# A change to a kernel

A Trainium2 kernel in raw Bass. Each change is traced through the code before it is run; then its result is given, and at the end why.

## The inputs

From the reference program:

~~~python
D_MODEL = 1024
BATCH = 1
SEQ = 512
DEPTH = 1
DEC_BATCH = 1
DEC_SEQ = 1024
PAST_LEN = 128
GRID_W = 64
HEAD_DIM = 64
N_Q_HEADS = 8
N_KV_HEADS = 2
Q_PER_KV = N_Q_HEADS // N_KV_HEADS
ATTN_WIDTH = N_Q_HEADS * HEAD_DIM
KV_WIDTH = N_KV_HEADS * HEAD_DIM
POOL_WINDOWS = (2, 4, 8, 16)
N_POOL_GROUPS = len(POOL_WINDOWS)
POOL_WIDTH = D_MODEL - ATTN_WIDTH
POOL_GROUP_DIM = POOL_WIDTH // N_POOL_GROUPS
MIX_WIDTH = ATTN_WIDTH + POOL_WIDTH
IN_WIDTH = ATTN_WIDTH + 2 * KV_WIDTH + POOL_WIDTH
D_FF = 4 * D_MODEL
Q_BLOCK = 128
ROPE_THETA = 10000.0
EPS = 1e-6
kernel_name = "hymba_attn_pool_encoder"
_drawn_inputs = setup_inputs
def setup_inputs(seed: int = 0) -> dict:
    key = jax.random.key(seed)
    ks = jax.random.split(key, 13)
    f32 = jnp.float32
    def nrm(k, shape, scale):
        return jax.random.normal(k, shape, f32) * scale
    return {
        "x_prompt": nrm(ks[0], (BATCH, SEQ, D_MODEL), 1.0),
        "x_sample": nrm(ks[1], (DEC_BATCH, DEC_SEQ, D_MODEL), 1.0),
        "norm1_g": 1.0 + nrm(ks[2], (DEPTH, D_MODEL), 0.05),
        "w_in": nrm(ks[3], (DEPTH, D_MODEL, IN_WIDTH), D_MODEL ** -0.5),
        "q_norm_g": 1.0 + nrm(ks[4], (DEPTH, HEAD_DIM), 0.05),
        "k_norm_g": 1.0 + nrm(ks[5], (DEPTH, HEAD_DIM), 0.05),
        "w_pool": nrm(ks[6], (DEPTH, N_POOL_GROUPS, POOL_GROUP_DIM, POOL_GROUP_DIM), POOL_GROUP_DIM ** -0.5),
        "pool_scale": 1.0 + nrm(ks[7], (DEPTH, POOL_WIDTH), 0.1),
        "w_out": nrm(ks[8], (DEPTH, MIX_WIDTH, D_MODEL), MIX_WIDTH ** -0.5),
        "norm2_g": 1.0 + nrm(ks[9], (DEPTH, D_MODEL), 0.05),
        "w_up": nrm(ks[10], (DEPTH, D_MODEL, D_FF), D_MODEL ** -0.5),
        "w_down": nrm(ks[11], (DEPTH, D_FF, D_MODEL), D_FF ** -0.5),
    }
def setup_inputs(seed=0):
    import zlib
    import numpy as np
    out = dict(_drawn_inputs(seed))
    spreads = {}
    factors = {'q_norm_g': 8.0, 'k_norm_g': 8.0}
    for name, (base, spread) in spreads.items():
        noise = np.random.default_rng([zlib.crc32(name.encode()), seed]).standard_normal(out[name].shape)
        drawn = base * np.exp(spread * noise) if base else spread * noise
        out[name] = __import__('jax').numpy.asarray(drawn.astype(out[name].dtype))
    for name, factor in factors.items():
        out[name] = (out[name] * factor).astype(out[name].dtype)
    return out
~~~

## The kernel

This version passes the check below. Parts that the changes do not touch are left out, as marked.

~~~python
from contextlib import ExitStack
import numpy as np
import concourse.bass as bass
from concourse import mybir
ALU = mybir.AluOpType
ACT = mybir.ActivationFunctionType
AX = mybir.AxisListType
F32 = mybir.dt.float32
F32R = mybir.dt.float32r
P = 128
D = 1024
KT = D // P
HEAD = 64
NQ, NKV = 8, 2
NQK = NQ + NKV
ATT = NQ * HEAD
QKW = NQK * HEAD
QKVW = ATT + 2 * NKV * HEAD
GROUPS = 4
WINDOWS = (2, 4, 8, 16)
INW = QKVW + GROUPS * P
SEQ_P, SEQ_S = 512, 1024
T = SEQ_P + SEQ_S
TT = T // P
NB = T // 512
FF = 4 * D
FC = 256
# ... lines 28 to 33 stand in the diff
GRID_W = 64
SEQS = ((0, SEQ_P), (SEQ_P, SEQ_S))
UP0 = (0, SEQ_P + 2 * PAD)
UPW = T + 4 * PAD
def hybrid_layer(nc, x, g1, w_in, gqk, w_pool, pool_scale, w_out, g2, w_up, w_down,
                 ident_d, rope_d, edge_d, y):
    with ExitStack() as ctx:
        def sem(name):
            return ctx.enter_context(nc.semaphore(name))
        def at(name, off, shape, dt=F32):
            return nc.alloc_sbuf_tensor_at(name, [P] + shape, dt, offset=BASE + off)
        BASE = 640
        ident = at("ident", 0, [P])
        edge = at("edge", 512, [GROUPS, 2 * PAD])
        pscale = at("pscale", 768, [GROUPS])
# ... lines 49 to 52 left out
        mexp = at("mexp", 992, [NQK])
        nmax = at("nmax", 1056, [2, 4])
        rsum = at("rsum", 1088, [2, 4])
        rinv = at("rinv", 1120, [2, 4])
        msx = at("msx", 1152, [1])
# ... lines 58 to 64 stand in the diff
        h2hi = at("h2hi", X, [KT, T], F32R)
# ... lines 66 to 72 stand in the diff
        junk = at("junk", X + 18944, [D])
# ... lines 74 to 79 stand in the diff
        wilo = at("wilo", S + 40960, [KT, INW], F32R)
        hThi = at("hThi", S + 81920, [2, KT, 256], F32R)
        hTlo = at("hTlo", S + 81920 + 16384, [2, KT, 256], F32R)
        W = S + 114688
        xin = at("xin", W, [2, D])
        xs = at("xs", W + 8192, [D])
        qk = at("qk", W + 12288, [NQK, HEAD])
        qksq = at("qksq", W + 14848, [NQK, HEAD])
        KA = at("KA", S, [NKV, T], F32R)
        KB = at("KB", S + 12288, [NKV, T], F32R)
        prob = at("prob", S + 24576, [2, 4, SEQ_S])
        pThi = at("pThi", S + 57344, [2, 512], F32R)
        pTlo = at("pTlo", S + 61440, [2, 512], F32R)
# ... lines 93 to 95 left out
        sw = at("sw", S + 75776, [2, SEQ_S + 2 * PAD])
# ... lines 97 to 99 left out
        dhi = at("dhi", S + 90368, [2, 512], F32R)
        dlo = at("dlo", S + 94464, [2, 512], F32R)
        woraw = at("woraw", S + 98560, [KT, D])
        h2lo = at("h2lo", R, [KT, T], F32R)
        R2 = R + 49152
        wohi = at("wohi", R2, [KT, D], F32R)
        wolo = at("wolo", R2 + 32768, [KT, D], F32R)
        C = R2 + 65536
# ... lines 108 to 110 left out
        g2b = at("g2b", C + 20480, [D])
# ... lines 112 to 120 left out
        wdraw = at("wdraw", C + 49152, [FT, D])
        relu = at("relu", C + 57344, [512])
        hsq = at("hsq", C + 59392, [512])
# ... lines 124 to 137 stand in the diff
        ssx_done = sem("ssx_done")
        msx_done = sem("msx_done")
# ... lines 140 to 158 left out
        rope_done = sem("rope_done")
        qkT_done = sem("qkT_done")
# ... lines 161 to 170 stand in the diff
        s_done = sem("s_done")
        max_done = sem("max_done")
        exp_done = sem("exp_done")
        inv_done = sem("inv_done")
        norm_done = sem("norm_done")
        pT_done = sem("pT_done")
        pT_hi = sem("pT_hi")
        pT_lo = sem("pT_lo")
        pv_done = sem("pv_done")
# ... lines 180 to 182 left out
        wp_hi = sem("wp_hi")
        wp_lo = sem("wp_lo")
# ... lines 185 to 191 stand in the diff
        g2_in = sem("g2_in")
        x2_in = [sem(f"x2_in{i}") for i in range(2)]
# ... lines 194 to 205 left out
        y_in = [sem(f"y_in{b}") for b in range(NB)]
# ... lines 207 to 218 left out
        acc_done = sem("acc_done")
# ... lines 220 to 226 stand in the diff
                self.nkt = self.len // P
                self.jobs = [(qb, half) for qb in range(self.nk) for half in range(2)]
# ... lines 229 to 242 stand in the diff
            pair, idx = pair + (idx + ahead) // s.per, (idx + ahead) % s.per
            if isinstance(pair, int) and pair >= NQ // 2:
                if s.n == 1:
                    return None
# ... lines 247 to 252 stand in the diff
        def _(sp):
# ... lines 254 to 257 left out
            sp.dma_start(gqkb[:], gqk.partition_broadcast(P)).then_inc(const_in, 16)
# ... lines 259 to 268 stand in the diff
                sp.wait_ge(xs_done, t - 1)
# ... lines 270 to 277 left out
            with sp.Fori(2, TT // 2) as h:
# ... lines 279 to 282 left out
            load_rope(TT - 1, 1)
# ... lines 284 to 289 stand in the diff
            sp.dma_start(g2b[:], g2.partition_broadcast(P)).then_inc(g2_in, 16)
            sp.wait_ge(wo_hi, KT)
            sp.wait_ge(wo_lo, KT)
# ... lines 293 to 295 left out
            with sp.Fori(0, TT // 2 - 1) as h:
# ... lines 297 to 327 left out
            sp.wait_ge(y_out, 16 * NB)
        @block.tensor
        def _(pe):
# ... lines 331 to 334 left out
            def transpose_x(t):
                pe.wait_ge(xs_done, t + 1)
                pe.wait_ge(hT_lo, t)
                for k in range(KT):
                    mm = pe.transpose(psw[:, k * P:(k + 1) * P], xs[:, k * P:(k + 1) * P], ident[:])
                mm.then_inc(xT_done, 1)
            def project_qkv(t, i):
                buf, tok = i // 2, (i % 2) * P
                pe.wait_ge(hT_lo, t + 1)
                pe.wait_ge(qk_copied, t)
# ... lines 345 to 350 stand in the diff
            def project_u(p, buf):
                pe.wait_ge(u_saved, p)
                for g in range(GROUPS):
                    c0 = QKVW + g * P
                    for k in range(KT):
                        mm = three(ps[:, 4 + g // 2, (g % 2) * 256:(g % 2) * 256 + 256],
                                   wihi[:, k, c0:c0 + P], wilo[:, k, c0:c0 + P],
# ... lines 358 to 375 left out
                        transpose_qk(t, i)
# ... lines 377 to 398 stand in the diff
                                   start=False, stop=True)
                mm.then_inc(s_done, 1)
            def transpose_p(s, pair, idx, kt):
                if kt == 0:
                    pe.wait_ge(norm_done, 4 * s.job(pair, idx) + 4)
                for qt in range(4):
                    mm = pe.transpose(ps[:, 4 + kt % 2, qt * P:(qt + 1) * P],
                                      prob[:, idx % 2, qt, kt * P:(kt + 1) * P], ident[:])
                mm.then_inc(pT_done, 1)
            def values(s, pair, idx, kt):
                pe.wait_ge(pT_lo, s.tile(pair, idx, kt) + 1)
                if kt == 0:
                    pe.wait_ge(vg_done, NQ // 2 * s.n + pair + 1)
                out = ps[:, 6 + idx % 2]
                pe.matmul(out, Vg[:, kt], pThi[:, kt % 2], start=(kt == 0), stop=False)
                pe.matmul(out, Vg[:, kt], pTlo[:, kt % 2], start=False, stop=(kt == s.nkt - 1)
                          ).then_inc(pv_done, 1)
            def attend_pair(s, pair):
# ... lines 417 to 432 stand in the diff
                attend_pair(s, NQ // 2 - 1)
            pe.wait_ge(wp_lo, 1)
            for m in range(GROUPS * NB):
# ... lines 436 to 442 stand in the diff
                pe.wait_ge(c_lo, t + 1)
                if not isinstance(t, int) or t >= 2:
                    pe.wait_ge(x2_done, t - 1)
                for h in range(2):
                    for k in range(KT):
                        mm = three(ps[:, 2 * i + h], chi[:, i, k], clo[:, i, k],
# ... lines 449 to 451 left out
            def transpose_x2(t):
                pe.wait_ge(xs2_done, t + 1)
                pe.wait_ge(h2_lo, t)
                for k in range(KT):
# ... lines 456 to 462 stand in the diff
                for i in range(2):
# ... lines 464 to 481 left out
            def down_block(c, b):
                pe.wait_ge(hid_lo_done, (c * NB + b + 1) * FT)
# ... lines 484 to 508 left out
        def _(act):
            def copy(out, in_, **kw):
                return act.activation(out, in_, ACT.Copy, **kw)
            def square_x(t, i):
# ... lines 513 to 515 left out
                act.activation(junk[:], xin[:, i], ACT.Square, accum_out=ssx[:]).then_inc(ssx_done, 1)
            def split_hT(t, i):
                act.wait_ge(xT_done, t + 1)
# ... lines 519 to 526 stand in the diff
            split_wi(1)
# ... lines 528 to 533 left out
            def project_block(n, last):
                for i in range(4):
# ... lines 536 to 538 left out
                    copy(qk[:].rearrange("p h d -> p (h d)"), psw[:, 1024:1024 + QKW]).then_inc(qk_copied, 1)
                    copy(V[:, bass.ds(t, 1), :, 0:HEAD].rearrange("p a v d -> p (a v) d"),
                         ps[:, 3, P:2 * P].rearrange("p (v d) -> p v d", v=NKV)).then_inc(v_hi, 1)
# ... lines 542 to 549 left out
                    if i % 2:
                        p = n * 2 + i // 2
                        act.wait_ge(u_done, p + 1)
                        copy(up[:, :, bass.ds(p * 256 + PAD + 2 * PAD * ((n + 1) // 2), 256)],
                             psw[:, 2048:3072].rearrange("p (g c) -> p g c", g=GROUPS)).then_inc(u_saved, 1)
                        for tt in (t - 1, t):
                            act.wait_ge(qkT_done, tt + 1)
                            copy(QT[:, :, bass.ds(tt * P, P)],
                                 psw[:, 3072:3072 + 5 * P].rearrange("p (j c) -> p j c", j=5)
                                 ).then_inc(qkT_saved, 1)
# ... lines 560 to 611 stand in the diff
                    act.wait_ge(pv_done, s.tile(pair, idx, s.nkt - 1) + 1)
                    act.wait_ge(o_saved, j)
# ... lines 614 to 621 stand in the diff
                attend_pair(s, NQ // 2 - 1)
# ... lines 623 to 647 stand in the diff
                copy(chi[:, i], concat[:, :, bass.ds(t * P, P)]).then_inc(c_hi, 1)
            def square_x2(t, i):
# ... lines 650 to 652 left out
                act.activation(psw[:, 3072:4096], x2in[:, i], ACT.Square, accum_out=ssx[:]).then_inc(ss2_done, 1)
            def split_h2(t):
                act.wait_ge(xT2_done, t + 1)
                copy(h2hi[:, :, bass.ds(t * P, P)], psw[:, 2048:3072].rearrange("p (k c) -> p k c", k=KT)
                     ).then_inc(h2_hi, 1)
            def split_wu(c):
# ... lines 659 to 665 stand in the diff
            square_x2(0, 0)
            split_wu(0)
            with act.Fori(0, TT // 2 - 1) as h2:
# ... lines 669 to 676 left out
            def hidden(c, b):
                for f in range(FT):
# ... lines 679 to 682 left out
                    act.activation(relu[:], ps[:, 6 + f], ACT.Relu).then_inc(relu_done, 1)
                    act.wait_ge(relu_done, n + 1)
                    act.activation(hid_hi[:, b, f], relu[:], ACT.Square).then_inc(hid_hi_done, 1)
            def mlp_chunk(c, last):
# ... lines 687 to 689 left out
                copy(wdhi[:], wdraw[:]).then_inc(wd_hi, 1)
# ... lines 691 to 698 left out
        def _(dve):
            def minus(out, a, b):
                return dve.tensor_tensor(out, a, b.bitcast(F32), ALU.subtract)
            def scale_x(t, i):
                dve.wait_ge(rsx_done, t + 1)
                dve.wait_ge(xT_done, t)
                dve.scalar_tensor_tensor(xs[:], xin[:, i], rsx[:, 0:1], g1b[:], ALU.mult, ALU.mult
                                         ).then_inc(xs_done, 1)
            def split_hT(t, i):
                dve.wait_ge(hT_hi, t + 1)
                c0 = (i % 2) * P
                minus(hTlo[:, i // 2, :, c0:c0 + P], psw[:, 0:D].rearrange("p (k c) -> p k c", k=KT),
# ... lines 711 to 717 stand in the diff
            scale_x(1, 1)
# ... lines 719 to 726 left out
            def project_block(n, last):
                for i in range(4):
# ... lines 729 to 735 left out
                    dve.tensor_reduce(ssqk[:], qksq[:], AX.X, ALU.add).then_inc(qk_summed, 1)
# ... lines 737 to 745 left out
                    dve.tensor_tensor(qn[:], qn[:], gqkb[:], ALU.mult).then_inc(qg_done, 1)
# ... lines 747 to 750 left out
                    dve.tensor_tensor(r, qn[:], rope[:, i % 2, 0].unsqueeze(1).to_broadcast([P, NQK, HEAD]),
                                      ALU.mult).then_inc(cos_done, 1)
                    dve.wait_ge(cos_done, t + 1)
                    dve.wait_ge(sin_done, t + 1)
                    dve.tensor_tensor(r, r, qsin[:], ALU.add).then_inc(rope_done, 1)
# ... lines 756 to 774 stand in the diff
                c0 = s.start + qb * 512
# ... lines 776 to 808 stand in the diff
                    a = half * 64
                    c0 = s.start + qb * 512
# ... lines 811 to 821 stand in the diff
                attend_pair(s, NQ // 2 - 1)
# ... lines 823 to 835 stand in the diff
            def residual(t, i):
                dve.wait_ge(out_done, t + 1)
                dve.wait_ge(x2_in[i], 16 * (t // 2) + 16)
                dve.tensor_tensor(x2in[:, i], x2in[:, i], psw[:, i * 1024:(i + 1) * 1024], ALU.add
# ... lines 840 to 849 left out
            def split_wu(c):
                dve.wait_ge(wu_hi, c + 1)
                minus(wulo[:], wuraw[:], wuhi[:]).then_inc(wu_lo, 1)
            split_c(0, 0)
            split_c(1, 1)
            dve.wait_ge(g2_scaled, 1)
# ... lines 856 to 869 left out
            def hidden(c, b):
                for f in range(FT):
# ... lines 872 to 874 left out
                    dve.tensor_tensor(hsq[:], relu[:], relu[:], ALU.mult).then_inc(sq_done, 1)
                    dve.wait_ge(sq_done, n + 1)
                    dve.wait_ge(hid_hi_done, n + 1)
                    minus(hid_lo[:, b, f], hsq[:], hid_hi[:, b, f]).then_inc(hid_lo_done, 1)
            def accumulate(c, b):
                dve.wait_ge(y_in[b], 16)
                for t in range(4 * b, 4 * b + 4):
                    dve.wait_ge(down_done, c * TT + t + 1)
                    r = (t % 3) * 1024
                    dve.tensor_tensor(yacc[:, t], yacc[:, t], psw[:, r:r + 1024], ALU.add).then_inc(acc_done, 1)
            def mlp_chunk(c, last):
                hidden(c, 0)
                dve.wait_ge(wd_hi, c + 1)
                minus(wdlo[:], wdraw[:], wdhi[:]).then_inc(wd_lo, 1)
# ... lines 889 to 899 left out
        def _(pool):
# ... lines 901 to 903 left out
            pool.memset(up[:], 0.0).then_inc(pads, 1)
            pool.wait_ge(mexp_set, 1)
            def rsqrt_mean(out, tmp, total, eps, started, done, n):
                pool.tensor_tensor(tmp, total, eps, ALU.add).then_inc(started, 1)
                pool.wait_ge(started, n + 1)
                pool.tensor_tensor(out, tmp, mexp[:, 0:tmp.shape[1]], ALU.pow).then_inc(done, 1)
# ... lines 910 to 914 left out
            pool.tensor_scalar(g1b[:], g1b[:], D ** 0.5, 1.0, ALU.mult, ALU.mult).then_inc(g1_scaled, 1)
# ... lines 916 to 921 left out
            def project_block(n, last):
                for i in range(4):
# ... lines 924 to 935 left out
                    for to in range(2):
                        ins = pool.tensor_tensor(o4[:, :, :, to], q4[:, :, :, 1 - to],
                                                 sn[:, :, to].unsqueeze(1).to_broadcast([P, NQK, 2, HEAD // 4]),
                                                 ALU.mult)
                    ins.then_inc(sin_done, 1)
# ... lines 941 to 984 stand in the diff
                rsqrt_mean(rsx[:], msx[:], ssx[:], epsx[:], ms2_done, rs2_done, t)
            with pool.Fori(0, TT) as t:
                norm_x2(t)
def rope_tables():
    f32 = np.float32
# ... lines 990 to 992 left out
    for _, n in SEQS:
# ... lines 994 to 1038 left out
~~~

## The check

Each version is built for the chip and then run in the instruction-level simulator with its race detector on. The run must end, and the outputs must be finite and agree with the reference within bounds. A version can fail by a data race, a semaphore race, a deadlock, NaN or inf, wrong values, a read of memory that it has not written, or a refusal by the build. The simulator fills memory that was never written with NaN and refuses most reads of bytes that still belong to an earlier tile.

## Change 1, to the kernel above

~~~diff
--- before.py
+++ after.py
@@ -28,6 +28,7 @@
 FT = FC // P
 NCH = FF // FC
 PAD = 8
+WINDOW_STEPS = 2 * sum(g + 2 for g in range(GROUPS))
 EPS = 1e-6
 SCALE = HEAD ** -0.5
 THETA = 10000.0
@@ -58,7 +59,6 @@
         msqk = at("msqk", 1184, [NQK])
         epsx = at("epsx", 1248, [1])
         epsqk = at("epsqk", 1280, [NQK])
-        rcopy = at("rcopy", 1344, [2, 4])
         M = 1536
         X = M
         concat = at("concat", X, [KT, T])
@@ -66,7 +66,6 @@
         g1b = at("g1b", X, [D])
         gqkb = at("gqkb", X + 4096, [NQK, HEAD])
         rope = at("rope", X + 6656, [2, 2, HEAD])
-        wraw = at("wraw", X + 8704, [2, INW])
         qn = at("qn", X + 8704, [NQK, HEAD])
         qsin = at("qsin", X + 11264, [NQK, HEAD])
         roped = at("roped", X + 13824, [2, NQK, HEAD])
@@ -74,6 +73,7 @@
         up = at("up", X + 24576, [GROUPS, UPW])
         R = X + 24576 + 4 * GROUPS * UPW
         QT = at("QT", R, [5, T])
+        wraw = at("wraw", R, [KT, INW])
         V = at("V", R + 30720, [TT, NKV, 2 * HEAD], F32R)
         S = R + 43008
         wihi = at("wihi", S, [KT, INW], F32R)
@@ -124,14 +124,13 @@
         ps = ctx.enter_context(nc.psum_tensor("ps", [P, 8, 512], F32))
         psw = ps[:].rearrange("p b c -> p (b c)")
         const_in = sem("const_in")
-        w_in_in = [sem("w_in_in0"), sem("w_in_in1")]
+        w_in_in = [sem(f"w_in_in{k}") for k in range(KT)]
         x_in = [sem("x_in0"), sem("x_in1")]
         rope_in = [sem("rope_in0"), sem("rope_in1")]
         wi_hi = sem("wi_hi")
         wi_lo = sem("wi_lo")
         g1_scaled = sem("g1_scaled")
         g2_scaled = sem("g2_scaled")
-        inv_seen = sem("inv_seen")
         gq_scaled = sem("gq_scaled")
         pads = sem("pads")
         mexp_set = sem("mexp_set")
@@ -161,10 +160,10 @@
         qkT_saved = sem("qkT_saved")
         win_step = sem("win_step")
         win_done = sem("win_done")
-        d_done = sem("d_done")
+        win_edge = sem("win_edge")
         k_hi = sem("k_hi")
         k_lo = sem("k_lo")
-        k_dup = sem("k_dup")
+        k_dup = [sem("k_dup0"), sem("k_dup1")]
         vg_done = sem("vg_done")
         q_hi = sem("q_hi")
         q_lo = sem("q_lo")
@@ -185,7 +184,8 @@
         d_hi = sem("d_hi")
         d_lo = sem("d_lo")
         z_done = sem("z_done")
-        z_saved = sem("z_saved")
+        z_act = sem("z_act")
+        z_dve = sem("z_dve")
         wo_in = sem("wo_in")
         wo_hi = sem("wo_hi")
         wo_lo = sem("wo_lo")
@@ -220,7 +220,7 @@
         y_out = sem("y_out")
         block = ctx.enter_context(nc.Block())
         class Seq:
-            def __init__(self, n, jobs_before, tiles_before):
+            def __init__(self, n, jobs_before, tiles_before, groups_before):
                 self.n = n
                 self.start, self.len = SEQS[n]
                 self.nk = self.len // 512
@@ -229,14 +229,25 @@
                 self.per = len(self.jobs)
                 self.j0 = jobs_before
                 self.t0 = tiles_before
+                self.group = 2 // self.nk
+                self.groups = 4 // self.group
+                self.g0 = groups_before
             def job(self, pair, idx):
                 return self.j0 + pair * self.per + idx
             def tile(self, pair, idx, kt):
                 return self.t0 + (pair * self.per + idx) * self.nkt + kt
-        seqs = [Seq(0, 0, 0), Seq(1, 8, 8 * (SEQ_P // P))]
+            def score_group(self, pair, idx, u):
+                return self.g0 + (pair * self.per + idx) * self.groups + u
+        seqs = [Seq(0, 0, 0, 0), Seq(1, 8, 8 * (SEQ_P // P), 16)]
         JOBS = 8 + 16
-        def qk_slots(s):
-            return {0: [0, 1], 1: [2, 3]} if s.nk == 1 else {0: [0], 1: [1], 2: [2], 3: [3]}
+        def exp_groups(s, nxt, kt):
+            if not nxt or kt == 0:
+                return []
+            if kt < s.nkt - 1:
+                return [kt - 1] if kt - 1 < nxt[0].groups else []
+            return list(range(kt - 1, nxt[0].groups))
+        def tight(s, nxt, kt):
+            return nxt and kt == s.nkt - 1 and kt < nxt[0].groups
         def pair_kv(pair):
             return pair // (NQ // 2 // NKV)
         def later_job(s, pair, idx, ahead):
@@ -247,6 +258,12 @@
                 over = (pair - NQ // 2) * s.per + idx
                 return seqs[1], over // seqs[1].per, over % seqs[1].per
             return s, pair, idx
+        def z_saver(m):
+            return (z_act, m // 3 + 1) if m % 3 == 0 else (z_dve, m - m // 3)
+        def unit_columns(m):
+            g, b = m // NB, m % NB
+            s = min(b, 1)
+            return g, b, pool_pos(s) + b * 512 - SEQS[s][0]
         def pool_pos(s):
             return UP0[s] + PAD
         @block.sync
@@ -259,10 +276,7 @@
             sp.dma_start(edge[:], edge_d).then_inc(const_in, 16)
             sp.dma_start(pscale[:], pool_scale).then_inc(const_in, 16)
             for k in range(KT):
-                if k >= 2:
-                    sp.wait_ge(wi_hi, k - 1)
-                    sp.wait_ge(wi_lo, k - 1)
-                sp.dma_start(wraw[:, k % 2], w_in[k * P:(k + 1) * P]).then_inc(w_in_in[k % 2], 16)
+                sp.dma_start(wraw[:, k], w_in[k * P:(k + 1) * P]).then_inc(w_in_in[k], 16)
             sp.dma_start(rope[:, 0], rope_d[0]).then_inc(rope_in[0], 16)
             sp.dma_start(rope[:, 1], rope_d[1]).then_inc(rope_in[1], 16)
             def load_x(t, i):
@@ -284,6 +298,14 @@
             sp.wait_ge(u_done, TT // 2)
             sp.wait_ge(xT_done, TT)
             sp.wait_ge(rope_done, TT)
+            for seg, (c0, n) in enumerate(SEQS):
+                for ready, kx in ((k_hi, KA), (k_lo, KB)):
+                    sp.wait_ge(ready, seg + 1)
+                    for kv in range(NKV):
+                        a, b = kv * 64, (1 - kv) * 64
+                        sp.dma_start(kx[b:b + 64, kv, c0:c0 + n].bitcast(F32),
+                                     kx[a:a + 64, kv, c0:c0 + n].bitcast(F32)
+                                     ).then_inc(k_dup[seg], 16)
             sp.dma_start(wp_raw[:], w_pool.rearrange("g c e -> c g e")).then_inc(wp_in, 16)
             sp.dma_start(woraw[:], w_out.rearrange("(k p) n -> p k n", p=P)).then_inc(wo_in, 16)
             sp.wait_ge(z_done, GROUPS * NB)
@@ -345,6 +367,8 @@
                 pe.wait_ge(v_lo, t)
                 for out, c0, c1 in ((ps[:, 2, :], 0, 512), (ps[:, 3, 0:QKVW - 512], 512, QKVW)):
                     for k in range(KT):
+                        if i == 0 and c0 == 0:
+                            pe.wait_ge(wi_lo, k + 1)
                         mm = three(out, hThi[:, buf, k, tok:tok + P], hTlo[:, buf, k, tok:tok + P],
                                    wihi[:, k, c0:c1], wilo[:, k, c0:c1], k == 0, k == KT - 1)
                 mm.then_inc(qkv_done, 1)
@@ -377,22 +401,22 @@
             pe.wait_ge(const_in, 5 * 16)
             transpose_x(0)
             transpose_x(1)
-            pe.wait_ge(wi_hi, KT)
-            pe.wait_ge(wi_lo, KT)
             with pe.Fori(0, NB - 1) as n:
                 project_block(n, False)
             project_block(NB - 1, True)
-            def scores(s, pair, idx, qt):
+            def scores(s, pair, idx, u):
                 j = s.job(pair, idx)
-                if qt == 0:
+                if u == 0:
                     pe.wait_ge(q_lo, j + 1)
-                if not isinstance(j, int) or j > 0 or qt >= 2:
-                    pe.wait_ge(exp_done, 4 * j + qt - 1)
-                for h in range(s.nk):
-                    key0 = s.start + h * 512
-                    out = ps[:, 2 * (qt % 2) + h]
+                    pe.wait_ge(k_dup[s.n], 64)
+                if not isinstance(j, int) or j > 0 or u >= 2:
+                    pe.wait_ge(exp_done, 4 * j + (u - 1 if s.nk == 2 else 2 * u - 2))
+                kv = pair_kv(pair)
+                for h in range(2):
+                    qt = u * s.group + h // s.nk
+                    key0 = s.start + (h % s.nk) * 512
+                    out = ps[:, 2 * (u % 2) + h]
                     q = Qs[:, idx % 2, qt * P:(qt + 1) * P]
-                    kv = pair_kv(pair)
                     pe.matmul(out, q, KA[:, bass.ds(kv, 1), key0:key0 + 512].rearrange("p a c -> p (a c)"),
                               start=True, stop=False)
                     mm = pe.matmul(out, q, KB[:, bass.ds(kv, 1), key0:key0 + 512].rearrange("p a c -> p (a c)"),
@@ -417,16 +441,18 @@
                 for idx in range(s.per):
                     nxt = later_job(s, pair, idx, 1)
                     for kt in range(s.nkt):
-                        transpose_p(s, pair, idx, kt)
-                        if kt:
-                            if nxt:
-                                for qt in qk_slots(s).get(kt - 1, []):
-                                    scores(*nxt, qt)
-                            values(s, pair, idx, kt - 1)
-                    values(s, pair, idx, s.nkt - 1)
-            pe.wait_ge(k_dup, 2)
-            for qt in range(4):
-                scores(seqs[0], 0, 0, qt)
+                        if kt + 1 < s.nkt:
+                            transpose_p(s, pair, idx, kt + 1)
+                        elif nxt and not tight(s, nxt, kt):
+                            transpose_p(*nxt, 0)
+                        if nxt and kt < nxt[0].groups:
+                            scores(*nxt, kt)
+                        values(s, pair, idx, kt)
+                        if tight(s, nxt, kt):
+                            transpose_p(*nxt, 0)
+            for u in range(seqs[0].groups):
+                scores(seqs[0], 0, 0, u)
+            transpose_p(seqs[0], 0, 0, 0)
             for s in seqs:
                 with pe.Fori(0, NQ // 2 - 1) as pair:
                     attend_pair(s, pair)
@@ -436,7 +462,7 @@
                 g = m // NB
                 pe.wait_ge(d_lo, m + 1)
                 if m >= 4:
-                    pe.wait_ge(z_saved, m - 3)
+                    pe.wait_ge(*z_saver(m - 4))
                 three(ps[:, m % 4], wphi[:, g], wplo[:, g], dhi[:, m % 2], dlo[:, m % 2],
                       True, True).then_inc(z_done, 1)
             def project_out(t, i):
@@ -456,7 +482,6 @@
                     mm = pe.transpose(psw[:, 2048 + k * P:2048 + (k + 1) * P], xs2[:, k * P:(k + 1) * P], ident[:])
                 mm.then_inc(xT2_done, 1)
             pe.wait_ge(wo_lo, KT)
-            pe.wait_ge(z_saved, GROUPS * NB)
             project_out(0, 0)
             with pe.Fori(0, TT // 2 - 1) as h2:
                 t = h2 * 2 + 1
@@ -519,8 +544,8 @@
                 copy(hThi[:, i // 2, :, (i % 2) * P:(i % 2) * P + P],
                      psw[:, 0:D].rearrange("p (k c) -> p k c", k=KT)).then_inc(hT_hi, 1)
             def split_wi(k):
-                act.wait_ge(w_in_in[k % 2], 16 * (k // 2 + 1))
-                copy(wihi[:, k], wraw[:, k % 2]).then_inc(wi_hi, 1)
+                act.wait_ge(w_in_in[k], 16)
+                copy(wihi[:, k], wraw[:, k]).then_inc(wi_hi, 1)
             square_x(0, 0)
             split_wi(0)
             square_x(1, 1)
@@ -560,52 +585,49 @@
             with act.Fori(0, NB - 1) as n:
                 project_block(n, False)
             project_block(NB - 1, True)
+            def split_k(seg):
+                c0, n = SEQS[seg]
+                for kv in range(NKV):
+                    a = kv * 64
+                    ins = copy(KA[a:a + 64, kv, c0:c0 + n], QT[a:a + 64, 4, c0:c0 + n])
+                ins.then_inc(k_hi, 1)
             act.wait_ge(qkT_saved, TT)
             act.wait_ge(u_done, TT // 2)
-            for seg, (c0, n) in enumerate(SEQS):
-                for kv in range(NKV):
-                    for to in range(2):
-                        ins = copy(KA[to * 64:to * 64 + 64, kv, c0:c0 + n], QT[kv * 64:kv * 64 + 64, 4, c0:c0 + n])
-                ins.then_inc(k_hi, 1)
-            def duplicate_k(seg):
-                c0, n = SEQS[seg]
-                act.wait_ge(k_lo, seg + 1)
-                for kv in range(NKV):
-                    a, b = kv * 64, (1 - kv) * 64
-                    ins = copy(KB[b:b + 64, kv, c0:c0 + n], KB[a:a + 64, kv, c0:c0 + n].bitcast(F32))
-                ins.then_inc(k_dup, 1)
-            duplicate_k(0)
-            duplicate_k(1)
+            split_k(0)
             def split_q(s, pair, idx):
                 j = s.job(pair, idx)
                 qb, half = s.jobs[idx]
                 a = half * 64
                 c0 = s.start + qb * 512
-                if not isinstance(j, int) or j >= 2:
-                    act.wait_ge(s_done, 4 * j - 4)
+                if isinstance(j, int) and j == seqs[1].j0:
+                    act.wait_ge(s_done, seqs[0].score_group(0, j - 1, 0))
+                elif not isinstance(j, int) or j >= 2:
+                    act.wait_ge(s_done, s.score_group(pair, idx - 1, 0))
                 copy(Qs[a:a + 64, idx % 2], QT[a:a + 64, bass.ds(pair, 1), c0:c0 + 512]
                      .rearrange("p a c -> p (a c)")).then_inc(q_hi, 1)
-            def exps(s, pair, idx, qt):
-                j = s.job(pair, idx)
-                act.wait_ge(max_done, 4 * j + qt + 1)
-                if qt == 0:
-                    if isinstance(j, int) and j == seqs[1].j0:
-                        act.wait_ge(pT_done, seqs[0].tile(NQ // 2 - 1, seqs[0].per - 1, 0))
-                    elif not isinstance(j, int) or j >= 2:
-                        act.wait_ge(pT_done, s.tile(pair, idx - 1, 0))
-                act.activation(prob[:, idx % 2, qt, 0:s.len], psw[:, (qt % 2) * 1024:(qt % 2) * 1024 + s.len],
-                               ACT.Exp, bias=nmax[:, idx % 2, qt:qt + 1],
-                               accum_out=rsum[:, idx % 2, qt:qt + 1]).then_inc(exp_done, 1)
+            def exps(s, pair, idx, u):
+                act.wait_ge(max_done, s.score_group(pair, idx, u) + 1)
+                for qt in range(u * s.group, (u + 1) * s.group):
+                    c0 = (u % 2) * 1024 + (qt % s.group) * 512
+                    act.activation(prob[:, idx % 2, qt, 0:s.len], psw[:, c0:c0 + s.len],
+                                   ACT.Exp, bias=nmax[:, idx % 2, qt:qt + 1],
+                                   accum_out=rsum[:, idx % 2, qt:qt + 1]).then_inc(exp_done, 1)
+            def split_p(s, pair, idx, kt):
+                act.wait_ge(pT_done, s.tile(pair, idx, kt) + 1)
+                copy(pThi[:, kt % 2], ps[:, 4 + kt % 2]).then_inc(pT_hi, 1)
             def attend_pair(s, pair):
                 for idx in range(s.per):
                     j = s.job(pair, idx)
                     nxt = later_job(s, pair, idx, 1)
                     for kt in range(s.nkt):
-                        act.wait_ge(pT_done, s.tile(pair, idx, kt) + 1)
-                        copy(pThi[:, kt % 2], ps[:, 4 + kt % 2]).then_inc(pT_hi, 1)
-                        if kt and nxt:
-                            for qt in qk_slots(s).get(kt - 1, []):
-                                exps(*nxt, qt)
+                        if kt + 1 < s.nkt:
+                            split_p(s, pair, idx, kt + 1)
+                        elif nxt and not tight(s, nxt, kt):
+                            split_p(*nxt, 0)
+                        for u in exp_groups(s, nxt, kt):
+                            exps(*nxt, u)
+                        if tight(s, nxt, kt):
+                            split_p(*nxt, 0)
                         if kt == s.nkt - 2 and later_job(s, pair, idx, 2):
                             split_q(*later_job(s, pair, idx, 2))
                     a, b = (0, 64) if s.jobs[idx][1] == 0 else (64, 0)
@@ -614,8 +636,10 @@
                     copy(half_o[a:a + 64], ps[b:b + 64, 6 + idx % 2]).then_inc(o_half, 1)
             split_q(seqs[0], 0, 0)
             split_q(seqs[0], 0, 1)
-            for qt in range(4):
-                exps(seqs[0], 0, 0, qt)
+            for u in range(seqs[0].groups):
+                exps(seqs[0], 0, 0, u)
+            split_k(1)
+            split_p(seqs[0], 0, 0, 0)
             for s in seqs:
                 with act.Fori(0, NQ // 2 - 1) as pair:
                     attend_pair(s, pair)
@@ -623,25 +647,24 @@
             act.wait_ge(wp_in, 16)
             copy(wphi[:], wp_raw[:]).then_inc(wp_hi, 1)
             def split_d(m):
-                g, b = m // NB, m % NB
-                c0 = pool_pos(min(b, 1)) + b * 512 - SEQS[min(b, 1)][0]
+                g, b, c0 = unit_columns(m)
                 if m >= 2:
                     act.wait_ge(z_done, m - 1)
                 copy(dhi[:, m % 2], up[:, g, c0:c0 + 512]).then_inc(d_hi, 1)
-            act.wait_ge(d_done, 2 * GROUPS)
+            act.wait_ge(win_step, WINDOW_STEPS)
+            act.wait_ge(pv_done, seqs[1].tile(NQ // 2, 0, 0))
+            act.wait_ge(wo_in, 16)
             split_d(0)
             for m in range(GROUPS * NB):
                 if m + 1 < GROUPS * NB:
                     split_d(m + 1)
-                g, b = m // NB, m % NB
-                act.wait_ge(z_done, m + 1)
-                act.wait_ge(d_lo, m + 1)
-                copy(concat[:, 4 + g, b * 512:(b + 1) * 512], ps[:, m % 4], scale=pscale[:, g:g + 1]
-                     ).then_inc(z_saved, 1)
-            act.wait_ge(wo_in, 16)
-            act.wait_ge(pv_done, seqs[1].tile(NQ // 2, 0, 0))
-            for k in range(KT):
-                copy(wohi[:, k], woraw[:, k]).then_inc(wo_hi, 1)
+                if m < KT:
+                    copy(wohi[:, m], woraw[:, m]).then_inc(wo_hi, 1)
+                if m % 3 == 0:
+                    g, b, _ = unit_columns(m)
+                    act.wait_ge(z_done, m + 1)
+                    copy(concat[:, 4 + g, b * 512:(b + 1) * 512], ps[:, m % 4], scale=pscale[:, g:g + 1]
+                         ).then_inc(z_act, 1)
             def split_c(t, i):
                 if not isinstance(t, int) or t >= 2:
                     act.wait_ge(out_done, t - 1)
@@ -659,7 +682,8 @@
                 act.wait_ge(wu_in, 16 * c + 16)
                 act.wait_ge(up_done, FT * NB * c)
                 copy(wuhi[:], wuraw[:]).then_inc(wu_hi, 1)
-            act.wait_ge(z_saved, GROUPS * NB)
+            act.wait_ge(z_dve, GROUPS * NB - GROUPS)
+            act.wait_ge(z_act, GROUPS)
             act.wait_ge(o_saved, JOBS)
             split_c(0, 0)
             split_c(1, 1)
@@ -711,7 +735,7 @@
                       hThi[:, i // 2, :, c0:c0 + P]).then_inc(hT_lo, 1)
             def split_wi(k):
                 dve.wait_ge(wi_hi, k + 1)
-                minus(wilo[:, k], wraw[:, k % 2], wihi[:, k]).then_inc(wi_lo, 1)
+                minus(wilo[:, k], wraw[:, k], wihi[:, k]).then_inc(wi_lo, 1)
             dve.wait_ge(g1_scaled, 1)
             scale_x(0, 0)
             split_wi(0)
@@ -756,19 +780,14 @@
             with dve.Fori(0, NB - 1) as n:
                 project_block(n, False)
             project_block(NB - 1, True)
-            for seg, (c0, n) in enumerate(SEQS):
+            def split_k(seg):
+                c0, n = SEQS[seg]
                 dve.wait_ge(k_hi, seg + 1)
                 for kv in range(NKV):
                     a = kv * 64
                     ins = minus(KB[a:a + 64, kv, c0:c0 + n], QT[a:a + 64, 4, c0:c0 + n], KA[a:a + 64, kv, c0:c0 + n])
                 ins.then_inc(k_lo, 1)
-            for s in range(2):
-                for g, w in enumerate(WINDOWS):
-                    dve.wait_ge(win_done, s * GROUPS + g + 1)
-                    n, c0 = SEQS[s][1], pool_pos(s)
-                    first = PAD - w // 2
-                    dve.scalar_tensor_tensor(up[:, g, c0:c0 + n], sw[:, g % 2, first:first + n], 1.0 / w,
-                                             up[:, g, c0:c0 + n], ALU.mult, ALU.subtract).then_inc(d_done, 1)
+            split_k(0)
             def split_q(s, pair, idx):
                 qb, half = s.jobs[idx]
                 a, b = half * 64, (1 - half) * 64
@@ -776,33 +795,38 @@
                 dve.wait_ge(q_hi, s.job(pair, idx) + 1)
                 minus(Qs[b:b + 64, idx % 2], QT[a:a + 64, bass.ds(pair, 1), c0:c0 + 512]
                       .rearrange("p a c -> p (a c)"), Qs[a:a + 64, idx % 2]).then_inc(q_lo, 1)
-            def maxes(s, pair, idx, qt):
-                dve.wait_ge(s_done, 4 * s.job(pair, idx) + qt + 1)
-                dve.tensor_reduce(nmax[:, idx % 2, qt:qt + 1], psw[:, (qt % 2) * 1024:(qt % 2) * 1024 + s.len],
+            def maxes(s, pair, idx, u):
+                dve.wait_ge(s_done, s.score_group(pair, idx, u) + 1)
+                dve.tensor_reduce(nmax[:, idx % 2, u * s.group:(u + 1) * s.group],
+                                  psw[:, (u % 2) * 1024:(u % 2) * 1024 + 1024].rearrange("p (q c) -> p q c", c=s.len),
                                   AX.X, ALU.max, negate=True).then_inc(max_done, 1)
-            def inverse(s, pair, idx, qt):
-                dve.wait_ge(exp_done, 4 * s.job(pair, idx) + qt + 1)
-                dve.reciprocal(rinv[:, idx % 2, qt:qt + 1], rsum[:, idx % 2, qt:qt + 1]).then_inc(inv_done, 1)
+            def inverses(s, pair, idx, u):
+                q0, q1 = u * s.group, (u + 1) * s.group
+                dve.wait_ge(exp_done, 4 * s.job(pair, idx) + q1)
+                dve.reciprocal(rinv[:, idx % 2, q0:q1], rsum[:, idx % 2, q0:q1]).then_inc(inv_done, 1)
             def group_values(s, pair):
-                dve.wait_ge(pv_done, s.tile(pair, 0, 0))
+                if not isinstance(pair, int) or pair or s.n:
+                    dve.wait_ge(pv_done, s.tile(pair, 0, 0))
                 t0 = s.start // P
                 dve.tensor_copy(Vg[:, 0:s.nkt], V[:, t0:t0 + s.nkt, bass.ds(pair_kv(pair), 1), :]
                                 .rearrange("p t a d -> p t (a d)").bitcast(F32)).then_inc(vg_done, 1)
+            def split_p(s, pair, idx, kt):
+                dve.wait_ge(pT_hi, s.tile(pair, idx, kt) + 1)
+                minus(pTlo[:, kt % 2], ps[:, 4 + kt % 2], pThi[:, kt % 2]).then_inc(pT_lo, 1)
             def attend_pair(s, pair):
-                group_values(s, pair)
                 for idx in range(s.per):
                     nxt = later_job(s, pair, idx, 1)
-                    pending = []
                     for kt in range(s.nkt):
-                        dve.wait_ge(pT_hi, s.tile(pair, idx, kt) + 1)
-                        minus(pTlo[:, kt % 2], ps[:, 4 + kt % 2], pThi[:, kt % 2]).then_inc(pT_lo, 1)
-                        for qt in pending:
-                            inverse(*nxt, qt)
-                        pending = []
-                        if kt and nxt:
-                            for qt in qk_slots(s).get(kt - 1, []):
-                                maxes(*nxt, qt)
-                                pending.append(qt)
+                        if kt + 1 < s.nkt:
+                            split_p(s, pair, idx, kt + 1)
+                        elif nxt and not tight(s, nxt, kt):
+                            split_p(*nxt, 0)
+                        if nxt and kt < nxt[0].groups:
+                            maxes(*nxt, kt)
+                        for u in exp_groups(s, nxt, kt):
+                            inverses(*nxt, u)
+                        if tight(s, nxt, kt):
+                            split_p(*nxt, 0)
                         if kt == s.nkt - 2 and later_job(s, pair, idx, 2):
                             split_q(*later_job(s, pair, idx, 2))
                     qb, half = s.jobs[idx]
@@ -811,11 +835,17 @@
                     dve.wait_ge(o_half, s.job(pair, idx) + 1)
                     dve.tensor_tensor(concat[a:a + 64, bass.ds(pair, 1), c0:c0 + 512].rearrange("p a c -> p (a c)"),
                                       ps[a:a + 64, 6 + idx % 2], half_o[a:a + 64], ALU.add).then_inc(o_saved, 1)
+                nxt = later_job(s, pair, s.per - 1, 1)
+                if nxt:
+                    group_values(nxt[0], nxt[1])
+            group_values(seqs[0], 0)
             split_q(seqs[0], 0, 0)
             split_q(seqs[0], 0, 1)
-            for qt in range(4):
-                maxes(seqs[0], 0, 0, qt)
-                inverse(seqs[0], 0, 0, qt)
+            for u in range(seqs[0].groups):
+                maxes(seqs[0], 0, 0, u)
+                inverses(seqs[0], 0, 0, u)
+            split_k(1)
+            split_p(seqs[0], 0, 0, 0)
             for s in seqs:
                 with dve.Fori(0, NQ // 2 - 1) as pair:
                     attend_pair(s, pair)
@@ -823,13 +853,14 @@
             dve.wait_ge(wp_hi, 1)
             minus(wplo[:], wp_raw[:], wphi[:]).then_inc(wp_lo, 1)
             for m in range(GROUPS * NB):
-                g, b = m // NB, m % NB
-                c0 = pool_pos(min(b, 1)) + b * 512 - SEQS[min(b, 1)][0]
-                dve.wait_ge(d_hi, m + 1)
-                minus(dlo[:, m % 2], up[:, g, c0:c0 + 512], dhi[:, m % 2]).then_inc(d_lo, 1)
-            for k in range(KT):
-                dve.wait_ge(wo_hi, k + 1)
-                minus(wolo[:, k], woraw[:, k], wohi[:, k]).then_inc(wo_lo, 1)
+                if m < KT:
+                    dve.wait_ge(wo_hi, m + 1)
+                    minus(wolo[:, m], woraw[:, m], wohi[:, m]).then_inc(wo_lo, 1)
+                if m % 3:
+                    g, b, _ = unit_columns(m)
+                    dve.wait_ge(z_done, m + 1)
+                    dve.tensor_scalar(concat[:, 4 + g, b * 512:(b + 1) * 512], ps[:, m % 4],
+                                      pscale[:, g:g + 1], None, ALU.mult).then_inc(z_dve, 1)
             def split_c(t, i):
                 dve.wait_ge(c_hi, t + 1)
                 minus(clo[:, i], concat[:, :, bass.ds(t * P, P)], chi[:, i]).then_inc(c_lo, 1)
@@ -941,44 +972,53 @@
             with pool.Fori(0, NB - 1) as n:
                 project_block(n, False)
             project_block(NB - 1, True)
-            steps = 0
+            steps = [(s, g, m) for s in range(2) for g in range(GROUPS) for m in range(g + 2)]
+            def window_step(k):
+                s, g, m = steps[k]
+                n, w = SEQS[s][1], WINDOWS[g]
+                if k:
+                    pool.wait_ge(win_step, k)
+                if m <= g:
+                    size = n + 2 * PAD - (2 << m) + 1
+                    src = up[:, g, UP0[s]:UP0[s] + n + 2 * PAD] if m == 0 else sw[:, (m + 1) % 2]
+                    pool.tensor_tensor(sw[:, m % 2, 0:size], src[:, 0:size], src[:, 1 << m:(1 << m) + size],
+                                       ALU.add).then_inc(win_step, 1)
+                    return
+                first = PAD - w // 2
+                sums = sw[:, g % 2, first:first + n]
+                for e, part in enumerate((sums[:, 0:PAD], sums[:, n - PAD:n])):
+                    ins = pool.tensor_tensor(part, part, edge[:, g, e * PAD:(e + 1) * PAD], ALU.mult)
+                ins.then_inc(win_edge, 1)
+                pool.wait_ge(win_edge, s * GROUPS + g + 1)
+                pool.tensor_scalar(sums, sums, 1.0 / w, 1.0, ALU.mult, ALU.mult).then_inc(win_done, 1)
+                pool.wait_ge(win_done, s * GROUPS + g + 1)
+                c0 = pool_pos(s)
+                pool.tensor_tensor(up[:, g, c0:c0 + n], sums, up[:, g, c0:c0 + n], ALU.subtract
+                                   ).then_inc(win_step, 1)
+            assert len(steps) == WINDOW_STEPS
+            half = len(steps) // 2
             pool.wait_ge(u_saved, TT // 2)
             pool.wait_ge(u_done, TT // 2)
-            for s in range(2):
-                n = SEQS[s][1]
-                for g, w in enumerate(WINDOWS):
-                    size = n + 2 * PAD
-                    src = up[:, g, UP0[s]:UP0[s] + size]
-                    if s or g:
-                        pool.wait_ge(d_done, s * GROUPS + g)
-                    for m in range(g + 1):
-                        size -= 1 << m
-                        if m:
-                            pool.wait_ge(win_step, steps)
-                        pool.tensor_tensor(sw[:, m % 2, 0:size], src[:, 0:size], src[:, 1 << m:(1 << m) + size],
-                                           ALU.add).then_inc(win_step, 1)
-                        steps += 1
-                        src = sw[:, m % 2]
-                    pool.wait_ge(win_step, steps)
-                    first = PAD - w // 2
-                    for e, c0 in enumerate((first, first + n - PAD)):
-                        ins = pool.tensor_tensor(sw[:, g % 2, c0:c0 + PAD], sw[:, g % 2, c0:c0 + PAD],
-                                                 edge[:, g, e * PAD:(e + 1) * PAD], ALU.mult)
-                    ins.then_inc(win_done, 1)
-            def normalize(s, pair, idx):
-                for qt in range(4):
-                    pool.wait_ge(inv_done, 4 * s.job(pair, idx) + qt + 1)
-                    pool.tensor_tensor(rcopy[:, idx % 2, qt:qt + 1], rinv[:, idx % 2, qt:qt + 1],
-                                       mexp[:, 0:1], ALU.mult).then_inc(inv_seen, 1)
-                    p = prob[:, idx % 2, qt, 0:s.len]
-                    pool.tensor_scalar(p, p, rinv[:, idx % 2, qt:qt + 1], 1.0, ALU.mult, ALU.mult
-                                       ).then_inc(norm_done, 1)
+            step, invs = 0, 0
             for s in seqs:
-                with pool.Fori(0, NQ // 2) as pair:
+                for pair in range(NQ // 2):
                     for idx in range(s.per):
-                        normalize(s, pair, idx)
-            pool.wait_ge(g2_in, 16)
-            pool.tensor_scalar(g2b[:], g2b[:], D ** 0.5, 1.0, ALU.mult, ALU.mult).then_inc(g2_scaled, 1)
+                        for qt in range(4):
+                            if qt % s.group == 0:
+                                invs += 1
+                            pool.wait_ge(inv_done, invs)
+                            p = prob[:, idx % 2, qt, 0:s.len]
+                            pool.tensor_scalar(p, p, rinv[:, idx % 2, qt:qt + 1], 1.0, ALU.mult, ALU.mult
+                                               ).then_inc(norm_done, 1)
+                        for _ in range(2 if step < half else 1):
+                            if step < len(steps):
+                                window_step(step)
+                                step += 1
+            for m in range(GROUPS * NB):
+                g, b, c0 = unit_columns(m)
+                pool.wait_ge(d_hi, m + 1)
+                pool.tensor_tensor(dlo[:, m % 2], up[:, g, c0:c0 + 512], dhi[:, m % 2].bitcast(F32),
+                                   ALU.subtract).then_inc(d_lo, 1)
             def norm_x2(t):
                 pool.wait_ge(ss2_done, t + 1)
                 pool.wait_ge(xs2_done, t)
~~~

### Trace

1. Hunks in order.
 - Constant `WINDOW_STEPS`. `rcopy` dropped. `wraw` grows to `[KT, INW]` and moves to R.
 - Semaphores: `w_in_in` per k; `inv_seen` and `d_done` dropped; `win_edge` new; `k_dup` becomes two; `z_saved` splits into `z_act`/`z_dve`.
 - `Seq` gains score groups; helpers `exp_groups`, `tight`, `z_saver`, `unit_columns`.
 - sync: eight weight loads without waits; K duplication by DMA.
 - tensor: per-k `wi_lo` waits, grouped scores on banks 0-3, transposes one tile ahead on banks 4/5, z bank waits.
 - scalar: `split_k`, grouped exps, new z tail. vector: the same regrouping, new tail.
 - gpsimd: whole window filter interleaved with normalisation, then `dlo`; the `rcopy` ops and the `g2b` scaling go.

2. `wraw` at R. INW = 768 + 512 = 1280, so it spans 8·1280·4 = 40960 bytes, over QT (30720) and most of V (up to 43008). Could QT or V be written while `wraw` is still read? The first `project_qkv` waits `wi_lo` up to 8 before its last matmuls, and the V copy follows the projection (its wait is left out, but it reads that PSUM result). `wi_lo` = 8 means both splits have finished reading. R+40960 stays below S = R+43008, so `wihi` is untouched.

3. K duplication. Each segment has 2 tensors × 2 kv = 4 DMAs, or 64, and `pe.wait_ge(k_dup[s.n], 64)` wants the whole total, so no partial count can satisfy it. Sources are gated by `k_hi`/`k_lo` at seg+1. For segment 1, ACT runs `split_k(1)` after the first exps, DVE likewise, and these need only `k_dup[0]`. No cycle. ACT and DVE write half a while the DMA writes half b.

4. Groups. Sequence 0: nk 1, group 2, groups 2, 8 jobs, 16 groups. Sequence 1: group 1, groups 4, g0 = 16. Bank reuse: for nk 1, u = 0, the wait is 4j-2, exactly the previous job's first two exps. For nk 2, u = 2, it is 4j+1, the exp of group 0. At j = 8, u = 0, it is 31, above the needed 30; u = 1 gives 32. All of these close.

5. `Qs` reuse: j = 8 waits `score_group(0,7,0)` = 14 groups, i.e. jobs 0 to 6; j = 9 waits 16, through job 7. Both cover job j-2.

6. Pipeline order. Sequence 0 (nkt 4): scores groups at kt 0 and 1, exps at kt 1 and 2, next transpose at kt 3. At the hand-over to sequence 1, groups = 4 makes kt 3 tight: scores 3 precedes values(3), exps 2 and 3 run, and only then comes `transpose_p(*nxt, 0)`. `scores(nxt,3)` needs exp group 1, issued at kt 2. Does `transpose_p(kt+1)` overwrite bank (kt+1)%2 early? `values(kt-1)` ran before it and waited `pT_lo` for that tile. `pThi` is rewritten only after `pT_done`, which follows those matmuls in TensorE's program order. Values bank 6+idx%2: `pT_lo` for (j,0) is queued on DVE after the `o_saved` add of j-2, and VectorE's queue is strict FIFO.

7. `prob`, `rinv`: exps of j+1 follow `split_p` tiles of job j, hence all transposes of j-1. `inv_done` counts 2 per job, then 4; Pool's `invs` rises at `qt % s.group == 0`, the same numbers.

8. Window steps: per sequence 2+3+4+5 = 14, in total 28 = `WINDOW_STEPS`. Sizes: m=0 gives n+15, m=1 n+13, as the old subtraction did. Every step after the first waits `win_step` k; the three-part final step waits `win_edge` and `win_done` at s·4+g+1. With 24 jobs, seven take 2 steps and fourteen take 1: all 28 run before the `dlo` loop. ACT's wait of 28 is reachable.

9. z tail. NB = 3, so 12 units. m%3==0 gives 4 `z_act`; the other 8 give `z_dve`. `z_saver`: m=1→1, m=2→2, m=4→3, correct. Final waits 8 and 4 match. `dhi` for m waits `z_done` m-1, and `dlo` follows `d_hi`, so both slots are free. `wohi` (R2 = S+6144 on) overlays KA, KB and prob, after `pv_done` at its full total. Pool operands in the `dlo` loop are all SBUF. DVE's `tensor_scalar` reads one PSUM tensor and an SBUF pointer scalar, which is legal.

10. Removed block on gpsimd: which increments went with it? `inv_seen` and the `rcopy` writes have no remaining reader in print. Also removed are
 `pool.wait_ge(g2_in, 16)` and
 `pool.tensor_scalar(g2b[:], g2b[:], D ** 0.5, ...).then_inc(g2_scaled, 1)`.
 Are they added back lower down? The added side goes from the `dlo` loop straight to `def norm_x2(t)`, and the hunk header's 53 new lines are all accounted for: 44 added and 9 context. After it stand only the `rsqrt_mean` call and the `Fori` over `norm_x2`.

11. Who waits on it? The vector engine still runs `split_c(0, 0)`, `split_c(1, 1)`, `dve.wait_ge(g2_scaled, 1)`, and `g2_scaled = sem("g2_scaled")` is still declared. Its only printed increment was the deleted one. The earlier Pool scaling increments `g1_scaled`. Some DVE, ACT and sync lines are unseen, but no added line anywhere names `g2_scaled`, and the removed op was the very scaling that this wait guards.

12. Consequence: DVE passes the z tail, issues `c_lo` up to 2, and stops with `g2_scaled` at 0. The residual adds queued behind never run, so PE stalls at its `x2_done` wait, `ssx` for the second norm is never formed, and sync never reaches `y_out` 16·NB. An unsatisfiable wait ends as a hang on every schedule.

13. Weighing: the regrouping, bank reuse and counters close with exact numbers, and no race or illegal operand shows earlier. The deleted `g2_scaled` increment is certain to be met regardless of timing. The forecast is a deadlock at `dve.wait_ge(g2_scaled, 1)`.

Verdict before the run: it deadlocks (chance of passing: 3 in 100).

### Result

The version deadlocked.

~~~text
DeadlockException: Deadlock detected!
simulate(): machine quiescent with 5 timeline(s) still parked — deadlock:
  The program has branches, so an instruction said to be still to come may never run.
  Core 0: DVE is stuck at I-5468 (EventSemaphore, just before kernel.py:870): g2_scaled (Sem116) is 0 and must be >= 1. Nothing found on this core adds to it.
  Core 0: PL is stuck at I-6254 (EventSemaphore, just before kernel.py:938): ss2_done (Sem185) is 0 and must be >= 1. ACT I-4225 (Activation, kernel.py:676) would add 1, but comes 1 instruction after I-4224, where ACT is stuck; 3 more instructions would add to it.
  Core 0: ACT is stuck at I-4224 (EventSemaphore, just before kernel.py:676): x2_done (Sem182) is 0 and must be >= 1. DVE I-5469 (TensorTensor, kernel.py:870) would add 1, but comes 1 instruction after I-5468, where DVE is stuck; 3 more instructions would add to it.
  Core 0: SP is stuck at I-6282 (FusedRegOps, just before kernel.py:322): x2_done (Sem182) is 0 and must be >= 1. DVE I-5469 (TensorTensor, kernel.py:870) would add 1, but comes 1 instruction after I-5468, where DVE is stuck; 3 more instructions would add to it.
  Core 0: PE is stuck at I-2518 (EventSemaphore, just before kernel.py:482): xs2_done (Sem188) is 0 and must be >= 1. DVE I-5472 (TensorScalarPtr, kernel.py:875) would add 1, but comes 3 instructions after I-5468, where DVE is stuck; 3 more instructions would add to it.
~~~

## Trying a fix

Steps 10 and 11 found it: DVE at I-5468 needs `g2_scaled` >= 1, the value is 0 and nothing adds to it. The other four stuck engines follow from that. The deleted `g2_in` wait and `g2b` scaling must return on Pool, after the `dlo` loop.

~~~diff
--- before.py
+++ after.py
@@ -1020,4 +1020,6 @@
                 pool.tensor_tensor(dlo[:, m % 2], up[:, g, c0:c0 + 512], dhi[:, m % 2].bitcast(F32),
                                    ALU.subtract).then_inc(d_lo, 1)
+            pool.wait_ge(g2_in, 16)
+            pool.tensor_scalar(g2b[:], g2b[:], D ** 0.5, 1.0, ALU.mult, ALU.mult).then_inc(g2_scaled, 1)
             def norm_x2(t):
                 pool.wait_ge(ss2_done, t + 1)
~~~

`g2b` starts at S+92160 and overlays parts of `dhi` and `dlo`. SP loads it only after `z_done` reaches 12, which needs Pool's twelve `d_lo` increments; after that loop the wait closes, before it a cycle would form. The load also follows every use of those buffers. One increment satisfies DVE. The remaining risk is a wrong value or race in the second half, which the deadlock kept from running; its printed counts appear consistent, so passing is likely. Chance of passing: 89 in 100.

The patched version passed the check.

The pass confirms that the restored lines end the deadlock and that the outputs agree with the reference within bounds; the patched version was not run on a chip. The patch cures the fault: `g2b` is scaled again before use. It undoes only that deletion. The try's "must return on Pool" is too strict: DVE could do the scaling instead, after a `g2_in` wait, still incrementing and awaiting `g2_scaled`; that was not run. No hunk was tested alone.

## Why change 1 failed

The deciding rule is that a semaphore wait for more than the semaphore's value needs an increment. It comes from the code and the message; the Trainium skill's hang-debugging page lists unsatisfiable waits as a cause of hangs, so a chip would hang too (not run). Before the change, Pool's scaling after normalisation supplied it. Deleting the wait instead would have left `g2b` without its factor `D ** 0.5`.

The trace in hindsight. The forecast was right. Steps 10 to 12 decided it. Step 11 could not see every engine line; the message closes that doubt.

Step 10 is false in "44 added and 9 context": the hunk has 43 added and 10 context lines, still 53.

Step 12 is false in "PE stalls at its `x2_done` wait": PE is stuck at I-2518 on `xs2_done`. The printed `x2_done` wait asks for `t - 1`, so it first asks for more than 0 at t = 2.

The run reached the waits that lead into the second norm, so no earlier hang stands in the K duplication, grouped scores, window steps or z tail. The patched version keeps these parts and passes.

To carry over. When a change rewrites a block on one engine, list every `then_inc` in the removed lines and check that each wait left on that semaphore can still reach its count from the increments that remain or are added.
